# A change to a kernel

A Trainium2 kernel in raw Bass for eight cores. Each change is traced through the code before it is run; then its result is given, and at the end why.

## The inputs

From the reference program:

~~~python
D_MODEL = 1024
BATCH = 8
SEQ = 4096
DEPTH = 1
MIX_WIDTH = D_MODEL
ATT_HEAD_DIM = 64
ATT_HEADS = (MIX_WIDTH // 2) // ATT_HEAD_DIM
ATT_KV_HEADS = max(1, ATT_HEADS // 4)
ATT_GROUP = ATT_HEADS // ATT_KV_HEADS
ATT_SCALE = ATT_HEAD_DIM ** -0.5
WINDOW = 128
BLOCK = WINDOW
N_BUCKETS = 32
MAX_DISTANCE = 128
HG_DK = 128
HG_DV = 128
HG_HEADS = (MIX_WIDTH // 2) // HG_DV
CHUNK = 64
N_EXPERTS = 32
TOP_K = 4
D_FF = D_MODEL
SWIGLU_LIMIT = 7.0
SWIGLU_ALPHA = 1.702
EPS = 1e-5
ATT_Q = ATT_HEADS * ATT_HEAD_DIM
ATT_KV = ATT_KV_HEADS * ATT_HEAD_DIM
HG_K = HG_HEADS * HG_DK
HG_V = HG_HEADS * HG_DV
OUT_IN = ATT_Q + HG_V
IN_SIZES = (ATT_Q, ATT_KV, ATT_KV, HG_K, HG_K, HG_V, HG_V)
IN_COLS = sum(IN_SIZES)
IN_SPLITS = tuple(sum(IN_SIZES[:j + 1]) for j in range(len(IN_SIZES) - 1))
kernel_name = 'hymba_swa_sink_hgrn2_moe_adaln'
def setup_inputs(seed: int = 0) -> dict:
    key = jax.random.key(seed)
    ks = jax.random.split(key, 24)
    f32 = jnp.float32
    L = DEPTH
    def nrm(k, shape, scale):
        return scale * jax.random.normal(k, shape, f32)
    return {
        'x': nrm(ks[0], (BATCH, SEQ, D_MODEL), 1.0),
        'c': nrm(ks[1], (BATCH, D_MODEL), 1.0),
        'w_ada': nrm(ks[2], (L, D_MODEL, 6 * D_MODEL), 0.5 * D_MODEL ** -0.5),
        'b_ada': nrm(ks[3], (L, 6 * D_MODEL), 0.02),
        'g_mix': 1.0 + nrm(ks[4], (L, D_MODEL), 0.02),
        'w_in': nrm(ks[5], (L, D_MODEL, IN_COLS), D_MODEL ** -0.5),
        'b_in': nrm(ks[6], (L, IN_COLS), 0.02),
        'attn_sinks': nrm(ks[7], (L, ATT_HEADS), 0.5),
        'rel_bias': nrm(ks[8], (N_BUCKETS, ATT_HEADS), 0.5),
        'hg_lb': nrm(ks[9], (L + 1, HG_K), 1.0),
        'hg_norm_w': 1.0 + nrm(ks[10], (L, HG_DV), 0.02),
        'w_out': nrm(ks[11], (L, OUT_IN, D_MODEL), OUT_IN ** -0.5),
        'b_out': nrm(ks[12], (L, D_MODEL), 0.02),
        'g_ffn': 1.0 + nrm(ks[13], (L, D_MODEL), 0.02),
        'w_router': nrm(ks[14], (L, D_MODEL, N_EXPERTS), D_MODEL ** -0.5),
        'b_router': nrm(ks[15], (L, N_EXPERTS), 0.01),
        'w_gate_up': nrm(ks[16], (L, N_EXPERTS, D_MODEL, 2 * D_FF), D_MODEL ** -0.5),
        'b_gate_up': nrm(ks[17], (L, N_EXPERTS, 2 * D_FF), 0.02),
        'w_down': nrm(ks[18], (L, N_EXPERTS, D_FF, D_MODEL), D_FF ** -0.5),
        'b_down': nrm(ks[19], (L, N_EXPERTS, D_MODEL), 0.02),
        'g_final': 1.0 + nrm(ks[20], (D_MODEL,), 0.02),
    }
~~~

## The kernel

This version passes the check below. Parts that the changes do not touch are left out, as marked.

~~~python
import contextlib
import math
import numpy as np
import concourse.bass as bass
import concourse.mybir as mybir
from concourse.bass_utils import run_bass_kernel_spmd
F32 = mybir.dt.float32
BF16 = mybir.dt.bfloat16
AF = mybir.ActivationFunctionType
ALU = mybir.AluOpType
AX = mybir.AxisListType
D = 1024
NE = 32
EPS = 1e-5
ATT_SCALE = 64 ** -0.5
IN_COLS = 2816
NEG = -30000.0
PV_C, PV_GMIX, PV_GFFN, PV_BADA, PV_BIN, PV_BQ, PV_LB, PV_NW, PV_SINK, PV_BGU = 0, 8, 16, 24, 72, 94, 98, 106, 107, 111
NPV = PV_BGU + 512
TT = 256
STRIDE = 4096
NS = TT // 128
MAXT = 4 * 4096 // TT + NE // 2
# ... lines 24 to 27 left out
OP_NS = {"pe": 230, "act": 620, "dve": 700, "pool": 1270, "sp": 80}
LAT_NS = {"pe": 250, "act": 180, "dve": 120, "pool": 180, "sp": 0}
class Sched:
    STREAMS = ("pe", "act", "dve", "pool", "sp")
    def __init__(self):
        self.ops = {s: [] for s in self.STREAMS}
        self.last_write = {}
        self.readers = {}
        self.dma_counts = {}
        self.last_dma = {}
        self.recorded = []
    def add(self, stream, fn, r=(), w=(), dma=None, ns=None, lat=None, act_set=None):
# ... lines 40 to 44 left out
        op.stream, op.fn, op.dma, op.sig, op.tok = stream, fn, dma is not None, False, None
# ... lines 46 to 62 left out
        op.after = [d for d, raw in deps.values()]
# ... lines 64 to 68 left out
        for d, raw in deps.values():
            if d.dma or d.stream != stream or op.dma:
                need = True
            else:
                need = stream != "pe"
            if need:
                op.deps.append(d)
                d.sig = True
        for x in r:
            self.readers.setdefault(x, []).append(op)
        for x in w:
            self.last_write[x] = op
            self.readers[x] = []
        if op.dma:
            c = self.dma_counts.get(dma, 0) + 16
            self.dma_counts[dma] = c
            op.tok = (("dma", dma), c)
        self.ops[stream].append(op)
        return op
    def hop(self, op, user):
        if user.chain is op or (user.stream == op.stream == "pe"):
            return 0
        return op.lat
    def links(self):
        before = [sorted({d.n for d in op.after} | ({op.chain.n} if op.chain is not None else set())) for op in self.recorded]
        users = [[] for _ in before]
        for i, ids in enumerate(before):
            for d in ids:
                users[d].append(i)
        return before, users
    def place(self, before, after, hop, rank, sets):
# ... lines 100 to 107 left out
        for i, op in enumerate(ops):
            if left[i] == 0:
                ready[op.stream].append(i)
        while len(seq) < len(ops):
            best = None
            for s in self.STREAMS:
                t0 = free[s]
                for i in ready[s]:
                    start = max(t0, at[i])
                    if sets and s == "act" and ops[i].act_set is not None and ops[i].act_set != cur_set:
                        key = (start + 1300, rank[i], i, s)
                    else:
                        key = (start, rank[i], i, s)
                    if best is None or key < best:
# ... lines 122 to 129 left out
            ready[s].remove(i)
            seq.append(i)
            for u in after[i]:
                at[u] = max(at[u], end[i] + hop(i, u))
                left[u] -= 1
                if left[u] == 0:
                    ready[ops[u].stream].append(u)
        return seq, end
    def order(self, rounds):
        ops = self.recorded
        before, users = self.links()
        def hop(i, u):
            return self.hop(ops[i], ops[u])
        path = [0] * len(ops)
        for i in range(len(ops) - 1, -1, -1):
            path[i] = ops[i].ns + max([hop(i, u) + path[u] for u in users[i]], default=0)
        best = None
        rank = [-x for x in path]
        for r in range(rounds):
            seq, end = self.place(before, users, hop, rank, True)
            if best is None or max(end) < best[0]:
                best = (max(end), seq)
            if r + 1 < rounds:
                _, back = self.place(users, before, lambda i, u: hop(u, i), [-x for x in end], False)
                rank = [-x for x in back]
        self.ops = {s: [ops[i] for i in best[1] if ops[i].stream == s] for s in self.STREAMS}
        return best[0]
    def emit(self, nc, es, tag):
        for s in self.STREAMS:
            c = 0
            for op in self.ops[s]:
                if not op.dma and op.sig:
                    c += 1
                    op.tok = (("eng", s), c)
        keys = [("eng", s) for s in self.STREAMS] + [("dma", k) for k in self.dma_counts]
        sems = {}
        for k in keys:
            sems[k] = es.enter_context(nc.semaphore("%s_%s_%s" % (tag, k[0], k[1])))
        with nc.Block() as block:
            sched = self
            def run_stream(s, eng):
                waited = {}
                for op in sched.ops[s]:
                    need = {}
                    for d in op.deps:
                        k, v = d.tok
                        if k[0] == "dma" and k[1].startswith("T:"):
                            v = sched.dma_counts[k[1]]
                        if need.get(k, 0) < v:
                            need[k] = v
                    for k, v in need.items():
                        if waited.get(k, 0) < v:
                            eng.wait_ge(sems[k], v)
                            waited[k] = v
                    ins = op.fn(eng)
                    if op.dma:
                        ins.then_inc(sems[op.tok[0]], 16)
                    elif op.sig:
                        ins.then_inc(sems[op.tok[0]], 1)
                if s == "sp":
                    for k, c in sched.dma_counts.items():
                        if waited.get(("dma", k), 0) < c:
                            eng.wait_ge(sems[("dma", k)], c)
            @block.tensor
            def _(e):
                run_stream("pe", e)
            @block.scalar
            def _(e):
                run_stream("act", e)
            @block.vector
            def _(e):
                run_stream("dve", e)
            @block.gpsimd
            def _(e):
                run_stream("pool", e)
            @block.sync
            def _(e):
                run_stream("sp", e)
def moe(nc, keep, gt2bc, AB, pv, identb, cnt, pad, w_gu, w_dn, hs, ys):
    with contextlib.ExitStack() as es:
        def sb(name, shape, dt=F32):
            return es.enter_context(nc.sbuf_tensor(name, list(shape), dt))
        def sem(name):
            return keep.enter_context(nc.semaphore("m_" + name))
        NW = 3
        WG = [sb("WG%d" % i, [128, 8, 2 * D], BF16) for i in range(NW)]
        WD = [sb("WD%d" % i, [128, 8, D], BF16) for i in range(NW)]
        hrow = sb("hrow", [128, NS, D], BF16)
        hTm = sb("hTm", [128, 8, TT], BF16)
        aTm = sb("aTm", [128, 8, TT], BF16)
        GB = sb("GB", [128, 2, TT])
        UB = sb("UB", [128, 3, TT])
        SB_ = sb("SB", [128, 2, TT])
        XB = sb("XB", [128, 2, TT])
        Y = sb("Y", [128, NS, D])
        ZT = sb("ZT", [128, D], BF16)
        PG = [es.enter_context(nc.psum_tensor("pg%d" % i, [128, 512], F32)) for i in range(2)]
        PT = [es.enter_context(nc.psum_tensor("pt%d" % i, [128, 4, TT], BF16)) for i in range(2)]
        PD = [es.enter_context(nc.psum_tensor("pd%d" % i, [128, 512], F32)) for i in range(2 * NS)]
        zr, hld, hfree, hTr, tr_, gur, guf, gr, sgr, dv, actr, dr, yr, yst, wf = [
            sem(n) for n in ("zr", "hld", "hfree", "hTr", "tr", "gur", "guf", "gr", "sgr", "dv", "actr", "dr", "yr", "yst", "wf")]
        wl, wd, fl = [[sem("%s%d" % (n, i)) for i in range(NW + 1)] for n in ("wl", "wd", "fl")]
        def take(e, s, n=1):
            e.wait_ge(s, n).then_inc(s, -n)
        def free(e, v):
            h = v.val
            if isinstance(h, bass.RegisterHandles):
                h = h.handles[0]
            e.free_register(h)
        def each_tile(e, regs, ex, body):
            for reg, c in zip(regs, (NE + ex, 2 * NE + ex)):
                e.reg_load(reg, cnt[0:1, c:c + 1])
            with e.If_ne(regs[0], 0):
                with e.Fori(0, regs[0]) as i:
                    body(NS)
                free(e, i)
            e.end_ifs()
            with e.If_ne(regs[1], 0):
                body(1)
            e.end_ifs()
        def counts(e):
            return e.alloc_register("nfull"), e.alloc_register("nhalf")
        with nc.Block() as block:
            @block.sync
            def _(e):
                regs = counts(e)
                row = e.alloc_register("row")
                def load(ns):
                    w = ns * 128
                    take(e, hfree)
                    v = e.snap(row, min_val=0, max_val=NE * STRIDE - w)
                    e.dma_start(out=hrow[:, 0:ns, :], in_=hs[bass.DynSlice(v, w), :].rearrange("(s p) c -> p s c", p=128)).then_inc(hld, 16)
                    vc = e.get_value_cache()
                    free(e, vc.lookup(v * D))
                    free(e, vc.lookup(v * D * 2))
                    free(e, v)
                    e.reg_add(row, row, w)
                e.wait_ge(zr, 1)
                for ex in range(NE):
                    e.wait_ge(fl[ex % (NW + 1)], 16 * (ex // (NW + 1) + 1))
                    e.reg_mov(row, ex * STRIDE)
                    each_tile(e, regs, ex, load)
                take(e, hfree)
                e.dma_start(out=hrow[:, 0, :], in_=hs[0:128, :]).then_inc(hld, 16)
            def transposes(e):
                take(e, hld, 16)
                for sub in range(NS):
                    for kc in range(8):
                        ins = e.transpose(out=PT[kc // 4][:, kc % 4, sub * 128:(sub + 1) * 128], in_=hrow[:, sub, kc * 128:(kc + 1) * 128], identity=identb[:, :])
                ins.then_inc(tr_, 1)
            @block.tensor
            def _(e):
                regs = counts(e)
                e.wait_ge(zr, 1)
                transposes(e)
                for ex in range(NE):
                    W, WDs = WG[ex % NW], WD[ex % NW]
                    def body(ns):
                        w = ns * 128
                        take(e, hTr)
                        for c in range(8):
                            take(e, guf)
                            for gu in range(2):
                                for kc in range(8):
                                    ins = e.matmul(PG[c % 2][:, gu * w:(gu + 1) * w], lhsT=W[:, kc, c * 256 + gu:c * 256 + 256:2], rhs=hTm[:, kc, 0:w],
                                                   start=(kc == 0), stop=(kc == 7))
                            ins.then_inc(gur, 1)
                        transposes(e)
                        for kc in range(8):
                            take(e, actr)
                            for sub in range(ns):
                                for dh in range(2):
                                    ins = e.matmul(PD[sub * 2 + dh][:, :], lhsT=aTm[:, kc, sub * 128:(sub + 1) * 128],
                                                   rhs=WDs[:, kc, dh * 512:(dh + 1) * 512], start=(kc == 0), stop=(kc == 7))
                        ins.then_inc(dr, 1)
                    e.wait_ge(wl[ex % NW], 64 * (ex // NW + 1))
                    e.wait_ge(wd[ex % NW], 32 * (ex // NW + 1))
                    each_tile(e, regs, ex, body)
            def evict_T(e):
                take(e, tr_)
                for kc in range(8):
                    ins = e.activation(out=hTm[:, kc, :], in_=PT[kc // 4][:, kc % 4, :], func=AF.Identity,
                                       scale=AB[:, 16 + kc:17 + kc], bias=AB[:, 24 + kc:25 + kc])
                ins.then_inc(hTr, 1)
                e.sem_inc(hfree, 1)
            @block.scalar
            def _(e):
                regs = counts(e)
                row = e.alloc_register("yrow")
                e.reg_mov(row, 0)
                e.sem_inc(hfree, 1)
                evict_T(e)
                def body(ns):
                    w = ns * 128
                    for c in range(8):
                        take(e, gr)
                        e.activation(out=SB_[:, c % 2, 0:w], in_=GB[:, c % 2, 0:w], func=AF.Sigmoid, scale=1.702).then_inc(sgr, 1)
                    evict_T(e)
                    take(e, yr)
                    v = e.snap(row, min_val=0, max_val=MAXT * TT - w)
                    e.dma_start(out=ys[bass.DynSlice(v, w), :].rearrange("(s p) c -> p s c", p=128), in_=Y[:, 0:ns, :]).then_inc(yst, 16)
                    vc = e.get_value_cache()
                    free(e, vc.lookup(v * D))
                    free(e, vc.lookup(v * D * 4))
                    free(e, v)
                    e.reg_add(row, row, w)
                for ex in range(NE):
                    each_tile(e, regs, ex, body)
                e.wait_ge(yst, 16)
            @block.vector
            def _(e):
                regs = counts(e)
                e.sem_inc(guf, 2)
                e.sem_inc(yst, 16)
                for ex in range(NE):
                    def body(ns):
                        w = ns * 128
                        def mul_sig(c):
                            take(e, sgr)
                            e.tensor_tensor(out=XB[:, c % 2, 0:w], in0=GB[:, c % 2, 0:w], in1=SB_[:, c % 2, 0:w], op=ALU.mult).then_inc(dv, 1)
                        def act_out(c):
                            take(e, dv)
                            e.scalar_tensor_tensor(out=aTm[:, c, 0:w], in0=UB[:, c % 3, 0:w], scalar=8.0, in1=XB[:, c % 2, 0:w],
                                                   op0=ALU.min, op1=ALU.mult).then_inc(actr, 1)
                        for c in range(8):
                            bc = PV_BGU + ex * 16 + c * 2
                            if c >= 2:
                                act_out(c - 2)
                            take(e, gur)
                            e.tensor_scalar(GB[:, c % 2, 0:w], PG[c % 2][:, 0:w], pv[:, bc:bc + 1], 7.0, op0=ALU.add, op1=ALU.min).then_inc(gr, 1)
                            e.tensor_scalar(UB[:, c % 3, 0:w], PG[c % 2][:, w:2 * w], pv[:, bc + 1:bc + 2], -6.0, op0=ALU.add, op1=ALU.max).then_inc(guf, 1)
                            if c >= 1:
                                mul_sig(c - 1)
                        mul_sig(7)
                        act_out(6)
                        act_out(7)
                        take(e, yst, 16)
                        take(e, dr)
                        for sub in range(ns):
                            for dh in range(2):
                                ins = e.tensor_tensor(out=Y[:, sub, dh * 512:(dh + 1) * 512], in0=PD[sub * 2 + dh][:, :],
                                                      in1=gt2bc[:, dh * 512:(dh + 1) * 512], op=ALU.mult)
                        ins.then_inc(yr, 1)
                    each_tile(e, regs, ex, body)
                    e.sem_inc(wf, 1)
            @block.gpsimd
            def _(e):
                def load_w(ex):
                    b = ex % NW
                    for q in range(4):
                        e.dma_start(out=WG[b][:, 2 * q:2 * q + 2, :],
                                    in_=w_gu[ex, q * 256:(q + 1) * 256, :].rearrange("(k p) n -> p k n", p=128)).then_inc(wl[b], 16)
                    for q in range(2):
                        e.dma_start(out=WD[b][:, 4 * q:4 * q + 4, :],
                                    in_=w_dn[ex, q * 512:(q + 1) * 512, :].rearrange("(k p) n -> p k n", p=128)).then_inc(wd[b], 16)
                e.memset(hrow[:, 1, :], 0.0)
                e.memset(ZT[:, :], 0.0).then_inc(zr, 1)
                def fill(ex):
                    e.indirect_dma_start(out=hs, out_offset=bass.IndirectOffsetOnAxis(ap=pad[:, ex:ex + 1], axis=0),
                                         in_=ZT[:, :], in_offset=None).then_inc(fl[ex % (NW + 1)], 16)
                e.wait_ge(zr, 1)
                fill(0)
                for ex in range(NE):
                    if ex >= NW:
                        e.wait_ge(wf, ex - NW + 1)
                    load_w(ex)
                    if ex + 1 < NE:
                        fill(ex + 1)
def final(nc, keep, acc, ys, gfin, b_dn, cst, gt2bc, comb, W4a, IDa, POSa, adj, iota_e, out, SEQ):
    S = Sched()
    NB = 5
    NG = 5
    NT = SEQ // 128
    with contextlib.ExitStack() as es:
        def sb(name, shape, dt=F32):
            return es.enter_context(nc.sbuf_tensor(name, list(shape), dt))
        XF = sb("XF", [128, NB, D])
        G = sb("G", [128, NG * 4, D])
        OF = sb("OF", [128, 2, D])
        SQ = sb("SQf", [128, D], BF16)
        gfbc = sb("gfbc", [128, D])
        st = sb("st", [128, 3 * NB])
        OH = sb("OHf", [128, 4 * (NT - 1), NE])
        PF = sb("PF", [128, NT, 4])
        PI = sb("PI", [128, NT, 4], I32)
        bdn = sb("bdn", [32, D])
        idf = sb("idf", [128, 128])
        CT = sb("CTf", [32, 2, 128])
        PC = [es.enter_context(nc.psum_tensor("pc%d" % i, [128, 512], F32)) for i in range(2)]
        PF2 = [es.enter_context(nc.psum_tensor("pf%d" % i, [128, 512], F32)) for i in range(4)]
        S.add("sp", lambda e: e.dma_start(out=bdn[:, :], in_=b_dn), w=["bdn"], dma="bdn")
        S.add("sp", lambda e: e.dma_start(out=idf[:, :], in_=cst[:, 0:128]), w=["idf"], dma="idf")
        S.add("sp", lambda e: e.dma_start(out=gfbc[:, :], in_=gfin.partition_broadcast(128)), w=["gf"], dma="gf")
        def rows_of(t0, t1):
            n4 = 4 * (t1 - t0)
            oh = OH[:, 0:n4, :]
            ida, pf, pi, pos = [a[:, t0:t1, :].rearrange("p t k -> p (t k)") for a in (IDa, PF, PI, POSa)]
            pin = ["PI%d" % t for t in range(t0, t1)]
            S.add("dve", lambda e: e.tensor_tensor(out=oh, in0=iota_e.unsqueeze(1).to_broadcast([128, n4, NE]),
                                                   in1=ida.unsqueeze(2).to_broadcast([128, n4, NE]), op=ALU.is_equal), w=["OH"])
            S.add("dve", lambda e: e.tensor_tensor(out=oh, in0=oh, in1=adj[:, :].unsqueeze(1).to_broadcast([128, n4, NE]), op=ALU.mult),
                  r=["OH"], w=["OH"])
            S.add("dve", lambda e: e.tensor_reduce(out=pf, in_=oh, axis=AX.X, op=ALU.add), r=["OH"], w=["PF"])
            S.add("dve", lambda e: e.tensor_tensor(out=pi, in0=pf, in1=pos, op=ALU.add), r=["PF"], w=pin)
        def load(t):
            b = t % NB
            S.add("sp", lambda e: e.dma_start(out=XF[:, b, :], in_=acc[t * 128:(t + 1) * 128, :]), w=["X%d" % b], dma="x%d" % b)
        def gather(t):
            for k in range(4):
                gk = (t % NG) * 4 + k
                S.add("pool", lambda e, k=k, gk=gk: e.indirect_dma_start(out=G[:, gk, :], out_offset=None, in_=ys,
                                                                         in_offset=bass.IndirectOffsetOnAxis(ap=PI[:, t, k:k + 1], axis=0)),
                      r=["PI%d" % t], w=["G%d" % gk], dma="g%d" % gk)
        def bias(t):
            p = t % 2
            S.add("pe", lambda e: e.transpose(out=PC[p][0:32, 0:128], in_=comb[:, t, :], identity=idf[:, :]), r=["idf"], w=["pbc%d" % p])
            S.add("act", lambda e: e.copy(out=CT[:, p, :], in_=PC[p][0:32, 0:128]), r=["pbc%d" % p], w=["CT%d" % p])
            for dh in range(2):
                q = 2 * p + dh
                S.add("pe", lambda e, dh=dh, q=q: e.matmul(PF2[q][:, :], lhsT=CT[:, p, :], rhs=bdn[:, dh * 512:(dh + 1) * 512], start=True, stop=True),
                      r=["CT%d" % p, "bdn"], w=["pbf%d" % q])
# ... lines 451 to 465 left out
        def finish(t):
            b, o = t % NB, t % 2
            rstd = st[:, 3 * b + 2:3 * b + 3]
            S.add("dve", lambda e: e.scalar_tensor_tensor(out=OF[:, o, :], in0=XF[:, b, :], scalar=rstd, in1=gfbc[:, :], op0=ALU.mult, op1=ALU.mult),
                  r=["X%d" % b, "rt%d" % b, "gf"], w=["O%d" % o])
            S.add("act", lambda e: e.dma_start(out=out[t * 128:(t + 1) * 128, :], in_=OF[:, o, :]), r=["O%d" % o], w=["out%d" % t], dma="o%d" % o)
        rows_of(0, 1)
        rows_of(1, NT)
        S.add("dve", lambda e: e.tensor_tensor(out=bdn[:, :], in0=bdn[:, :], in1=gt2bc[0:32, :], op=ALU.mult), r=["bdn"], w=["bdn"])
        for t in range(min(NB, NT)):
            load(t)
# ... lines 477 to 489 left out
        finish(NT - 1)
        S.emit(nc, keep, "f")
def build(SEQ=4096):
    nc = bass.Bass("TRN2", target_bir_lowering=False)
    NGRP = SEQ // 1024
    def din(name, shape):
        return nc.dram_tensor(name, list(shape), F32, kind="ExternalInput").ap()
# ... lines 497 to 509 left out
    brt = din("brt", [1, NE])
    w_gu = din("w_gu", [NE, D, 2 * D])
    w_dn = din("w_dn", [NE, D, D])
    b_dn = din("b_dn", [NE, D])
    gfin = din("gfin", [1, D])
    out = nc.dram_tensor("out", [SEQ, D], F32, kind="ExternalOutput").ap()
    scr = nc.dram_tensor("scr", [8, 2, 256], F32, kind="Internal").ap()
    hs = nc.dram_tensor("hs", [NE * STRIDE, D], BF16, kind="Internal").ap()
    ys = nc.dram_tensor("ys", [MAXT * TT, D], F32, kind="Internal").ap()
    acc = nc.dram_tensor("acc", [SEQ, D], F32, kind="Internal").ap()
    S = Sched()
    lane_stack = []
    def A(stream, fn, r=(), w=(), dma=None, **kw):
        if lane_stack:
            lane_stack[-1].append((stream, fn, tuple(r), tuple(w), dma, kw))
        else:
            S.add(stream, fn, r=r, w=w, dma=dma, **kw)
    def record(*calls):
        lane_stack.append([])
        for f, *args in calls:
            f(*args)
        return lane_stack.pop()
    def weave(*lanes):
        lanes = [ln for ln in lanes if ln]
        pos = [0] * len(lanes)
        while True:
            live = [i for i in range(len(lanes)) if pos[i] < len(lanes[i])]
            if not live:
                break
            i = min(live, key=lambda j: pos[j] / len(lanes[j]))
            stream, fn, r, w, dm, kw = lanes[i][pos[i]]
            A(stream, fn, r=r, w=w, dma=dm, **kw)
            pos[i] += 1
    with contextlib.ExitStack() as keep, contextlib.ExitStack() as es:
        def sbk(name, shape, dt=F32):
            return keep.enter_context(nc.sbuf_tensor(name, list(shape), dt))
        def sb(name, shape, dt=F32):
            return es.enter_context(nc.sbuf_tensor(name, list(shape), dt))
        def psum(name, shape, dt=F32):
            return es.enter_context(nc.psum_tensor(name, list(shape), dt))
        NTOK = SEQ // 128
        NSL = SEQ // 512
        gt2bc = sbk("gt2bc", [128, D])
        pv = sbk("pv", [128, NPV])
        identb = sbk("identb", [128, 128], BF16)
        cnt = sbk("cnt", [1, 3 * NE], I32)
        W4a = sbk("W4a", [128, NTOK, 4])
        IDa = sbk("IDa", [128, NTOK, 4])
        POSa = sbk("POSa", [128, NTOK, 4])
        cst2t = sbk("cst2t", [128, 256])
        adj = sbk("adj", [128, NE])
        AB = sbk("AB", [128, 32])
        comb = sbk("comb", [128, NTOK, NE])
        pad = sbk("pad", [128, NE], I32)
        x1 = sb("x1", [128, 2, D])
        x3 = sb("x3", [128, 4, D])
        xn = sb("xn", [128, 2, D], BF16)
        hT = sb("hT", [128, 8, 512], BF16)
        hx = sb("hx", [128, 2, D], BF16)
        RING = 4
        ring = sb("ring", [128, RING, 8, 256], BF16)
        Wd = sb("Wd", [128, 8, D], BF16)
        HG = sb("HG", [128, 12, 512])
        G2 = sb("G2", [128, 9, 512])
        AT = sb("AT", [128, 2, 512])
        den = sb("den", [128, 2, 256])
        PTb = sb("PTb", [128, 4, 512], BF16)
        BS = sb("BS", [128, 7, 512], BF16)
        XSb = sb("XSb", [128, 4, 512], BF16)
        E = sb("E", [128, 2, 8, 128])
        xT = sb("xT", [128, 8, 128])
        rows = sb("rows", [1, D], BF16)
        bvb = sb("bvb", [128, 640])
        wr = sb("wr", [128, 8, NE])
        brbc = sb("brbc", [128, NE])
        ident32 = sb("ident32", [128, 128])
        maskb = sb("maskb", [128, 4, 128], BF16)
        sc0 = sb("sc0", [128, 512], BF16)
        utri = sb("utri", [128, 128], BF16)
        onesf = sb("onesf", [128, 128])
        onesb = sb("onesb", [128, 128], BF16)
        zt = sb("zt", [128, 128])
        modT = sb("modT", [128, 48])
        sm = sb("sm", [128, 40])
        relbt = sb("relbt", [32, 8])
        qT = sb("qT", [128, 4, 4, 128], BF16)
        kT = sb("kT", [128, 2, 640], BF16)
        vA = sb("vA", [128, 2, 5, 128], BF16)
        aT = sb("aT", [128, 4, 512], BF16)
        mTh = sb("mTh", [128, 4, 512], BF16)
        hiA = sb("hiA", [128, 2, 4, 512], BF16)
        KDT = sb("KDT", [128, 4, 128], BF16)
        state = sb("state", [128, 4, 128])
        ST = sb("ST", [128, 7, 128])
        statebf = sb("statebf", [128, 4, 128], BF16)
        SBF = sb("SBF", [128, 7, 128], BF16)
# ... lines 606 to 608 left out
        PB = [psum("pb%d" % i, [128, 512]) for i in range(7)]
        PBh = psum("pbh", [128, 1024], BF16)
        N0, N1, S0, AV, G0, G1, R0 = range(7)
        def pbn(i):
            return "pb%d" % i
        lbd, lb, oml, esink = sm[:, 8:12], sm[:, 12:16], sm[:, 16:20], sm[:, 20:24]
        def rings(n):
            c = [0]
            def nxt():
                c[0] += 1
                return (c[0] - 1) % n
            return nxt
        nb_next, gb_next, at_next, den_next, pt_next, ql_next, kl_next, xs_next, dq_next, e_next, eb_next, bc_next, w_next, qe_next = [
            rings(k) for k in (2, 2, 2, 2, 4, 2, 2, 4, 2, 2, 2, 1, RING, 2)]
        G2N = ["g2_%d" % i for i in range(9)]
        DQ0, E0, EB0, BC0, EK0, OS0 = 0, 2, 4, 6, 7, 8
        def dma(eng, out_, in_, r=(), w=(), key=None, **kw):
            A(eng, lambda e: e.dma_start(out=out_, in_=in_), r=r, w=w, dma=key, **kw)
        def v3(ap, c=4):
            return ap.rearrange("p (c q) -> p c q", c=c)
        def lowp(fn):
            def g(e):
                with nc.allow_low_precision("sum of masked terms with one non-zero, or small integers"):
                    return fn(e)
            return g
        def hg(i):
            return HG[:, i, :]
        def g2(i):
            return G2[:, i, :]
        HGN = ["hg%d" % i for i in range(12)]
        dma("sp", pv[:, :], pvec, w=["pv"], key="ld0", lat=14000)
        dma("sp", ident32[:, :], cst[:, 0:128], w=["id32"], key="ld1")
        dma("sp", g2(0), cst[:, 128:640], w=[G2N[0]], key="ld2")
# ... lines 642 to 647 left out
        dma("sp", bvb[:, :], rowsin[1:2, 0:640].partition_broadcast(128), w=["bvb"], key="ldp", lat=40000)
        A("pool", lambda e: e.memset(onesf[:, :], 1.0), w=["onesf"])
        A("pool", lambda e: e.memset(onesb[:, :], 1.0), w=["onesb"])
        A("pool", lambda e: e.memset(sc0[:, :], 1.0), w=["sc0"])
        A("pool", lambda e: e.memset(v3(sc0[:, :], 8)[:, :, 0:1], 0.0), r=["sc0"], w=["sc0"])
        A("pool", lambda e: e.memset(state[:, :, :], 0.0), w=["st%d" % h for h in range(4)])
        A("pool", lambda e: e.memset(statebf[:, :, :], 0.0), w=["sbf%d" % h for h in range(4)])
        A("pool", lambda e: e.memset(BS[:, :, :], 0.0), w=["bs%d" % i for i in range(7)])
        A("pool", lambda e: e.memset(zt[:, :], 0.0), w=["zt"])
        A("pool", lambda e: e.memset(selb[:, :, :], 0.0), w=["sel", "selsum"])
        A("dve", lambda e: e.tensor_copy(out=identb[:, :], in_=ident32[:, :]), r=["id32"], w=["identb"])
        A("dve", lambda e: e.tensor_copy(out=utri[:, :], in_=cst2t[:, 0:128]), r=["cst2"], w=["utri"])
        A("dve", lambda e: e.tensor_copy(out=maskb[:, :, :], in_=v3(g2(0))), r=[G2N[0]], w=["maskb"])
        bu_view = pv[:, PV_BGU:PV_BGU + 512].rearrange("p (q t) -> p q t", t=2)[:, :, 1:2]
        condR = G2[:, 3:5, :].rearrange("p a (b c) -> p (a b) c", c=128)
        for dup in range(2):
            A("act", lambda e, dup=dup: e.activation(out=condR[:, 4 * dup:4 * dup + 4, :],
                                                     in_=pv[:, PV_C + 4 * dup:PV_C + 4 * dup + 4].unsqueeze(2).to_broadcast([128, 4, 128]), func=AF.Silu),
              r=["pv"], w=[G2N[3 + dup]], act_set="silu")
        A("act", lambda e: e.activation(out=esink, in_=pv[:, PV_SINK:PV_SINK + 4], func=AF.Exp), r=["pv"], w=["esink"], act_set="ex")
        A("dve", lambda e: e.tensor_tensor(out=lbd, in0=pv[:, PV_LB:PV_LB + 4], in1=pv[:, PV_LB + 4:PV_LB + 8], op=ALU.subtract),
          r=["pv"], w=["lbd"])
        A("act", lambda e: e.activation(out=lb, in_=lbd, func=AF.Sigmoid), r=["lbd"], w=["lb"], act_set="sig")
        A("act", lambda e: e.activation(out=oml, in_=lbd, func=AF.Sigmoid, scale=-1.0), r=["lbd"], w=["oml"], act_set="sig")
        A("dve", lambda e: e.tensor_scalar(bu_view, bu_view, 1.0, None, op0=ALU.add), r=["pv"], w=["pv"])
        A("pe", lambda e: e.matmul(PB[S0][0:8, 0:510], lhsT=relbt[:, :], rhs=g2(1)[0:32, 0:510], start=True, stop=True),
          r=["relbt", G2N[1]], w=[pbn(S0)])
# ... lines 675 to 678 left out
        HIN = ["hiA0", "hiA1"]
# ... lines 680 to 691 left out
        dma("sp", gt1bc, bada[:, 2 * D:3 * D].partition_broadcast(128), w=[G2N[5], G2N[6]], key="bg1")
        dma("sp", gt2bc[:, :], bada[:, 5 * D:6 * D].partition_broadcast(128), w=["gt2bc"], key="bg2")
        ada_order = [1, 0, 2, 1, 0, 2, 1, 0, 2, 0, 2, 0]
        for wi in (1, 0, 2, 4, 3, 5):
            for hf in range(2):
# ... lines 697 to 699 left out
                elif nb_ == 1:
                    buf, bres = HG[:, 0:8, :], HGN[0:8]
                else:
                    buf, bres = Wd[:, :, :].rearrange("p a b -> p (a b)").bitcast(F32).rearrange("p (a b) -> p a b", b=512), ["Wd0", "Wd1"]
                c0 = wi * D + hf * 512
# ... lines 705 to 709 left out
                if wi in (2, 5):
                    dst, dn = (gt1bc, [G2N[5], G2N[6]]) if wi == 2 else (gt2bc[:, :], ["gt2bc"])
                    A("dve", lambda e, pb=pb, dst=dst, hf=hf: e.tensor_tensor(out=dst[:, hf * 512:(hf + 1) * 512], in0=PB[pb][:, :],
                                                                              in1=dst[:, hf * 512:(hf + 1) * 512], op=ALU.add),
                      r=[pbn(pb)] + dn, w=dn)
                else:
                    m0 = wi * 8 + hf * 4
                    A("dve", lambda e, pb=pb: e.tensor_tensor(out=v3(g2(7)), in0=v3(PB[pb][:, :]), in1=ident32[:, :].unsqueeze(1).to_broadcast([128, 4, 128]),
                                                              op=ALU.mult), r=[pbn(pb), "id32"], w=[G2N[7]])
                    A("dve", lambda e, m0=m0: e.tensor_reduce(out=modT[:, m0:m0 + 4], in_=v3(g2(7)), axis=AX.X, op=ALU.add), r=[G2N[7]], w=["mod%d" % wi])
            if wi not in (2, 5):
                A("dve", lambda e, wi=wi: e.tensor_tensor(out=modT[:, wi * 8:(wi + 1) * 8], in0=modT[:, wi * 8:(wi + 1) * 8],
                                                          in1=pv[:, PV_BADA + wi * 8:PV_BADA + (wi + 1) * 8], op=ALU.add),
                  r=["mod%d" % wi, "pv"], w=["mod%d" % wi], ns=150)
            if wi in (0, 3):
                dst, scw, gcol = (0, 1, PV_GMIX) if wi == 0 else (16, 4, PV_GFFN)
# ... lines 726 to 758 left out
        def stats(xt, xres, junk, jres, col, tag):
            c0 = sm[:, col:col + 1]
            A("act", lambda e: e.activation(out=junk, in_=xt, func=AF.Square, accum_out=c0), r=xres, w=jres + ["ss" + tag], ns=1250)
            A("act", lambda e: e.activation(out=c0, in_=c0, func=AF.Ln, scale=1.0 / D, bias=EPS), r=["ss" + tag], w=["ss" + tag], ns=200, act_set="ex")
            A("act", lambda e: e.activation(out=c0, in_=c0, func=AF.Exp, scale=-0.5), r=["ss" + tag], w=["ss" + tag], ns=200, act_set="ex")
            return c0
        def load_w(blk):
            k = w_next()
            dma("pool", ring[:, k, :, :], w_in[:, blk * 256:(blk + 1) * 256].rearrange("(kc p) n -> p kc n", p=128), w=["ring%d" % k], key="ring%d" % k, lat=6000)
            return k
        def fm(k, c0, pb):
            for kc in range(8):
                A("pe", lambda e, kc=kc: e.matmul(PB[pb][:, :], lhsT=ring[:, k, kc, c0:c0 + 128], rhs=hT[:, kc, :], start=(kc == 0), stop=(kc == 7)),
                  r=["ring%d" % k] + ["hT%d" % t for t in range(2)], w=[pbn(pb)])
        def nbank():
            return (N0, N1)[nb_next()]
        def gbank():
            return (G0, G1)[gb_next()]
# ... lines 777 to 895 left out
        def halves(ap, BL):
            q = ap.rearrange("p (n j) -> p n j", j=BL)
            return q[:, :, BL // 2:BL], q[:, :, 0:BL // 2]
        def hgrn(s, h):
            p = s % 2
            slot = h
            QF, GS, SG = hg(slot), hg(4 + slot), hg(8 + slot)
# ... lines 903 to 930 left out
            for l, (BL, off) in enumerate(((8, 0), (16, 8), (32, 16), (64, 32))):
# ... lines 932 to 944 left out
                else:
                    A("act", lambda e, dq=dq, ee=ee, BL=BL: e.activation(out=halves(g2(ee), BL)[0], in_=halves(g2(dq), BL)[0], func=AF.Exp),
                      r=[G2N[dq]], w=[G2N[ee] + "u", G2N[ee]], ns=420, act_set="ex")
                    A("act", lambda e, dq=dq, ee=ee, BL=BL: e.activation(out=halves(g2(ee), BL)[1], in_=halves(g2(dq), BL)[1], func=AF.Exp, scale=-1.0),
                      r=[G2N[dq]], w=[G2N[ee] + "d", G2N[ee]], ns=420, act_set="ex")
                    A("pool", lambda e, ee=ee, ql=ql, BL=BL: e.tensor_tensor(out=halves(BS[:, ql, :], BL)[0], in0=halves(QF, BL)[0], in1=halves(g2(ee), BL)[0], op=ALU.mult),
                      r=[QFn, G2N[ee]], w=["bs%d" % ql], ns=700)
                    A("dve", lambda e, ee=ee, kl=kl, BL=BL: e.tensor_tensor(out=halves(BS[:, kl, :], BL)[1], in0=halves(SG, BL)[1], in1=halves(g2(ee), BL)[1], op=ALU.mult),
# ... lines 953 to 958 left out
                xs = xs_next()
                xss.append(xs)
                A("dve", lambda e, pb=pb, l=l, xs=xs: e.tensor_tensor(out=v3(XSb[:, xs, :]), in0=v3(PB[pb][:, :]), in1=maskb[:, l, :].unsqueeze(1).to_broadcast([128, 4, 128]),
                                                                    op=ALU.mult), r=[pbn(pb), "maskb"], w=["xs%d" % xs])
            b0, b1 = gbank(), gbank()
            for c in range(8):
                i, hh = divmod(c, 2)
                pb = b0 if hh == 0 else b1
                A("pe", lambda e, i=i, hh=hh, pb=pb: e.matmul(PB[pb][:, i * 128:(i + 1) * 128], lhsT=KDT[hh * 64:(hh + 1) * 64, i, :],
                                                              rhs=hv[hh * 64:(hh + 1) * 64, i, :], start=True, stop=True),
                  r=["KDT", hn], w=[pbn(pb)], ns=100)
            for c in range(8):
                i, hh = divmod(c, 2)
                pb = b0 if hh == 0 else b1
                src, sn = (state[:, h, :], "st%d" % h) if c == 0 else (ST[:, c - 1, :], "ST%d" % (c - 1))
                dst, dn = (state[:, h, :], "st%d" % h) if c == 7 else (ST[:, c, :], "ST%d" % c)
                A("dve", lambda e, src=src, dst=dst, c=c, i=i, pb=pb: e.scalar_tensor_tensor(out=dst, in0=src, scalar=EB[:, c * 64 + 63:c * 64 + 64],
                                                                                            in1=PB[pb][:, i * 128:(i + 1) * 128], op0=ALU.mult, op1=ALU.add),
# ... lines 977 to 979 left out
            for i in range(4):
# ... lines 981 to 984 left out
                for hh in range(2):
                    c = 2 * i + hh
                    lhs, ln = (statebf[:, h, :], "sbf%d" % h) if c == 0 else (SBF[:, c - 1, :], "SBF")
                    A("pe", lambda e, i=i, hh=hh, c=c, lhs=lhs, pb=pb: e.matmul(PB[pb][:, i * 128 + hh * 64:i * 128 + (hh + 1) * 64], lhsT=lhs,
                                                                             rhs=QE[:, c * 64:(c + 1) * 64], start=False, stop=(hh == 1)),
# ... lines 990 to 996 left out
            A("act", lambda e: e.activation(out=OS, in_=OS, func=AF.Exp, scale=-0.5), r=[OSn], w=[OSn], act_set="ex")
            A("dve", lambda e, pb=pb: e.scalar_tensor_tensor(out=OS, in0=PB[pb][:, :], scalar=pv[:, PV_NW:PV_NW + 1], in1=OS, op0=ALU.mult, op1=ALU.mult),
              r=[pbn(pb), "pv", OSn], w=[OSn], ns=750)
            A("pool", lambda e: e.tensor_tensor(out=mTh[:, h, :], in0=OS, in1=GS, op=ALU.mult), r=[OSn, GSn], w=["mTh%d" % h], ns=1400)
        def outproj(s):
            for i in range(4):
                t = s * 4 + i
                dma("sp", x3[:, i, :], x[t * 128:(t + 1) * 128, :], w=["x3_%d" % i], key="xb%d" % i)
                for dh in range(2):
                    pb = nbank()
                    mms = [(aT[:, c, i * 128:(i + 1) * 128], Wd[:, c, dh * 512:(dh + 1) * 512], ["aT", "Wd0"]) for c in range(4)]
                    mms += [(mTh[:, h, i * 128:(i + 1) * 128], Wd[:, 4 + h, dh * 512:(dh + 1) * 512], ["mTh%d" % h, "Wd1"]) for h in range(4)]
                    mms += [(onesb[0:1, :], rows[0:1, dh * 512:(dh + 1) * 512], ["onesb", "rows0"])]
                    for n_, (l_, r_, res) in enumerate(mms):
                        A("pe", lambda e, l_=l_, r_=r_, pb=pb, st_=(n_ == 0), sp_=(n_ == len(mms) - 1): e.matmul(PB[pb][:, :], lhsT=l_, rhs=r_, start=st_, stop=sp_),
                          r=res, w=[pbn(pb)])
                    A("dve", lambda e, pb=pb, dh=dh, i=i: e.tensor_tensor(out=x3[:, i, dh * 512:(dh + 1) * 512], in0=PB[pb][:, :],
                                                                       in1=x3[:, i, dh * 512:(dh + 1) * 512], op=ALU.add),
                      r=[pbn(pb), "x3_%d" % i], w=["x3_%d" % i])
                dma("sp", acc[t * 128:(t + 1) * 128, :], x3[:, i, :], r=["x3_%d" % i], w=["acc%d" % t], key="ac%d" % i)
        LG, M8, NM, SMC, EX = rt[:, 0:32], rt[:, 32:40], rt[:, 40:41], rt[:, 41:42], rt[:, 44:48]
        OH, OW, RK = rt[:, 64:192], rt[:, 192:320], rt[:, 320:352]
        I8, POSI = iu[:, 0:8], iu[:, 8:12]
        iota_e, ebase = cst2t[:, 128:160], cst2t[:, 160:192]
        def ke(ap):
            return ap.rearrange("p (k e) -> p k e", k=4)
        def ek(ap):
            return ap.rearrange("p (k e) -> p e k", k=4)
        def overk(ap):
            return ap.unsqueeze(1).to_broadcast([128, 4, NE])
        def overe(ap):
            return ap.unsqueeze(2).to_broadcast([128, 4, NE])
        def router(t):
# ... lines 1030 to 1067 left out
            for k in range(4):
                A("pool", lambda e, k=k: e.indirect_dma_start(
                    out=hs, out_offset=bass.IndirectOffsetOnAxis(ap=POSI[:, k:k + 1], axis=0), in_=hx[:, b, :], in_offset=None),
                  r=[hxn, "POSI"], w=["hs_%d_%d" % (t, k)], dma="hx%d" % b, ns=1150)
        def routers(s):
            for i in range(4):
                router(s * 4 + i)
        def zeros(s):
            nz = (MAXT - 4 * SEQ // TT) // (NSL - 4)
            for j in range(4 * SEQ // TT + (s - 2) * nz, 4 * SEQ // TT + (s - 1) * nz):
                for q in range(NS):
                    dma("sp", ys[j * TT + q * 128:j * TT + (q + 1) * 128, :].rearrange("p (a c) -> p a c", c=128),
                        zt[:, :].unsqueeze(1).to_broadcast([128, 8, 128]), r=["zt", "kTm%d" % (s % 2)], key="zy%d" % s)
        def heads(s):
            for h in range(4):
                hgrn(s, h)
        norm_in(0)
        qkv(0)
        inproj(0, 0)
        late_setup()
        for s in range(NSL):
            lane_i = [(inproj, s, 1), (attention, s)]
            if s + 1 < NSL:
                lane_i += [(norm_in, s + 1), (qkv, s + 1), (inproj, s + 1, 0)]
            lane_r = [(zeros, s)] if 2 <= s < NSL - 2 else []
            if s > 0:
                lane_r += [(routers, s - 1)]
            weave(record((heads, s)), record(*lane_i), record(*lane_r))
            outproj(s)
        routers(NSL - 1)
        A("pe", lambda e: e.matmul(PB[R0][:, 0:NE], lhsT=onesb[:, :], rhs=selb[:, 1, :], start=True, stop=True), r=["onesb", "selsum"], w=[pbn(R0)])
        CN, NB, NH, NT, CU, P0, P1 = [x1[:, 1, j * NE:(j + 1) * NE] for j in range(7)]
        prow, spare = cst2t[:, 224:225], x1[:, 1, 7 * NE:7 * NE + 1]
        q3 = x1[:, 0, :].rearrange("p (e j) -> p e j", j=32)
        A("dve", lambda e: e.tensor_copy(out=CN, in_=PB[R0][:, 0:NE]), r=[pbn(R0)], w=["x1_1"])
        A("dve", lambda e: e.tensor_tensor(out=q3, in0=CN.unsqueeze(2).to_broadcast([128, NE, 32]),
                                           in1=cst2t[:, 192:224].unsqueeze(1).to_broadcast([128, NE, 32]), op=ALU.is_gt),
          r=["x1_1", "cst2"], w=["x1_0"])
        A("dve", lambda e: e.tensor_reduce(out=NT, in_=q3, axis=AX.X, op=ALU.add), r=["x1_0"], w=["x1_1"])
        A("dve", lambda e: e.tensor_reduce(out=NB, in_=q3[:, :, 1:32:2], axis=AX.X, op=ALU.add), r=["x1_0"], w=["x1_1"])
        A("dve", lambda e: e.scalar_tensor_tensor(out=NH, in0=NB, scalar=-2.0, in1=NT, op0=ALU.mult, op1=ALU.add), r=["x1_1"], w=["x1_1"])
        A("dve", lambda e: e.tensor_copy(out=cnt[:, :], in_=x1[0:1, 1, 0:3 * NE]), r=["x1_1"], w=["cnt"])
        A("dve", lambda e: e.tensor_tensor_scan(out=CU, data0=onesf[:, 0:NE], data1=NT, initial=0.0, op0=ALU.mult, op1=ALU.add),
          r=["x1_1", "onesf"], w=["x1_1"])
        A("dve", lambda e: e.tensor_tensor(out=CU, in0=CU, in1=NT, op=ALU.subtract), r=["x1_1"], w=["x1_1"])
        A("dve", lambda e: e.scalar_tensor_tensor(out=adj[:, :], in0=CU, scalar=128.0, in1=ebase, op0=ALU.mult, op1=ALU.subtract),
          r=["x1_1", "cst2"], w=["adj"])
        A("dve", lambda e: e.tensor_scalar(P1, CN, 4096.0, 4096.0, op0=ALU.is_lt, op1=ALU.mult), r=["x1_1"], w=["x1_1"])
        A("dve", lambda e: e.scalar_tensor_tensor(out=P1, in0=P1, scalar=-1.0, in1=ebase, op0=ALU.add, op1=ALU.add), r=["x1_1", "cst2"], w=["x1_1"])
        A("dve", lambda e: e.tensor_reduce(out=spare, in_=P1, axis=AX.X, op=ALU.max), r=["x1_1"], w=["x1_1"])
        A("dve", lambda e: e.tensor_scalar(P0, CN, prow, None, op0=ALU.add), r=["x1_1", "cst2"], w=["x1_1"])
        A("dve", lambda e: e.tensor_scalar(P1, P0, 4096.0, None, op0=ALU.is_lt), r=["x1_1"], w=["x1_1"])
        A("dve", lambda e: e.tensor_tensor(out=P0, in0=P0, in1=ebase, op=ALU.add), r=["x1_1", "cst2"], w=["x1_1"])
        A("dve", lambda e: e.tensor_scalar(P0, P0, spare, None, op0=ALU.subtract), r=["x1_1"], w=["x1_1"])
        A("dve", lambda e: e.tensor_tensor(out=P0, in0=P0, in1=P1, op=ALU.mult), r=["x1_1"], w=["x1_1"])
        A("dve", lambda e: e.tensor_scalar(pad[:, :], P0, spare, None, op0=ALU.add), r=["x1_1"], w=["pad"])
        S.order(12)
        S.emit(nc, keep, "a")
        es.close()
        moe(nc, keep, gt2bc, AB, pv, identb, cnt, pad, w_gu, w_dn, hs, ys)
        final(nc, keep, acc, ys, gfin, b_dn, cst, gt2bc, comb, W4a, IDa, POSa, adj, iota_e, out, SEQ)
    return nc
def _t5_bucket(dist):
    n = np.maximum(dist, 0)
    nf = np.maximum(n, 1).astype(np.float32)
    large = 16 + (np.log(nf / np.float32(16)) / np.float32(math.log(128 / 16)) * np.float32(16)).astype(np.int32)
    large = np.minimum(large, 31)
    return np.where(n < 16, n, large)
def _static_tables():
    oh = np.zeros((32, 2, 255), np.float32)
    neg = np.zeros((8, 2, 255), np.float32)
    for u in range(255):
        if u <= 127:
            oh[_t5_bucket(np.array(u)), 1, u] = 1.0
            neg[:, 0, u] = NEG
        else:
            oh[_t5_bucket(np.array(u - 127)), 0, u] = 1.0
            neg[:, 1, u] = NEG
    cst = np.zeros((128, 768), np.float32)
    cst[:, 640:768] = np.eye(128, dtype=np.float32)[::-1]
    cst[:, 0:128] = np.eye(128, dtype=np.float32)
    s = np.arange(128)[:, None]
    t = np.arange(128)[None, :]
    cst[:, 128:256] = ((s // 8 == t // 8) & (t >= s)).astype(np.float32)
    for li, BL in enumerate((16, 32, 64)):
        cst[:, 256 + li * 128:384 + li * 128] = ((s // BL == t // BL) & (t % BL >= BL // 2) & (s % BL < BL // 2)).astype(np.float32)
    cst2 = np.zeros((128, 256), np.float32)
# ... lines 1155 to 1178 left out
_NC_CACHE = {}
def run(inputs, SEQ=4096, cores=8):
# ... lines 1181 to 1192 left out
    shared = dict(
        w_ada=f(inputs["w_ada"])[0], w_in=w_in, bada=f(inputs["b_ada"]), rowsin=rowsin, relb=f(inputs["rel_bias"]), ohb=oh, negb=neg, cst=cst, cst2=cst2,
        w_out=f(inputs["w_out"])[0], w_router=f(inputs["w_router"])[0], brt=f(inputs["b_router"]).reshape(1, NE),
        w_gu=f(inputs["w_gate_up"])[0], w_dn=f(inputs["w_down"])[0], b_dn=f(inputs["b_down"])[0], gfin=f(inputs["g_final"]).reshape(1, D))
    in_maps = []
    for b in range(cores):
        m = dict(shared)
        m["x"] = np.ascontiguousarray(x[b, :SEQ])
        m["pvec"] = _pack_pvec(b, f(inputs["c"]), f(inputs["g_mix"]), f(inputs["b_ada"]), b_in, f(inputs["g_ffn"]), f(inputs["hg_lb"]),
                               f(inputs["hg_norm_w"]), f(inputs["attn_sinks"]), f(inputs["b_gate_up"]))
        in_maps.append(m)
    if SEQ not in _NC_CACHE:
        _NC_CACHE[SEQ] = build(SEQ)
    res = run_bass_kernel_spmd(_NC_CACHE[SEQ], in_maps, core_ids=list(range(cores)))
    return res
def kernel(**inputs):
    res = run(inputs, SEQ=4096, cores=8)
    return np.stack([np.asarray(r["out"], dtype=np.float32) for r in res.results], axis=0)
~~~

## The check

Each version is built for the chip and then run in the instruction-level simulator with its race detector on. The run must end, and the outputs must be finite and agree with the reference within bounds. A version can fail by a data race, a semaphore race, a deadlock, NaN or inf, wrong values, a read of memory that it has not written, or a refusal by the build. The simulator fills memory that was never written with NaN and refuses most reads of bytes that still belong to an earlier tile.

## Change 1, to the kernel above

~~~diff
--- before.py
+++ after.py
@@ -212,8 +212,11 @@
         def sem(name):
             return keep.enter_context(nc.semaphore("m_" + name))
         NW = 3
-        WG = [sb("WG%d" % i, [128, 8, 2 * D], BF16) for i in range(NW)]
-        WD = [sb("WD%d" % i, [128, 8, D], BF16) for i in range(NW)]
+        WG = [sb("WG0", [128, 8, 2 * D], BF16)]
+        WD = [sb("WD0", [128, 8, D], BF16)]
+        for i in range(1, NW):
+            WG.append(sb("WG%d" % i, [128, 8, 2 * D], BF16))
+            WD.append(sb("WD%d" % i, [128, 8, D], BF16))
         hrow = sb("hrow", [128, NS, D], BF16)
         hTm = sb("hTm", [128, 8, TT], BF16)
         aTm = sb("aTm", [128, 8, TT], BF16)
@@ -302,8 +305,10 @@
                                     ins = e.matmul(PD[sub * 2 + dh][:, :], lhsT=aTm[:, kc, sub * 128:(sub + 1) * 128],
                                                    rhs=WDs[:, kc, dh * 512:(dh + 1) * 512], start=(kc == 0), stop=(kc == 7))
                         ins.then_inc(dr, 1)
-                    e.wait_ge(wl[ex % NW], 64 * (ex // NW + 1))
-                    e.wait_ge(wd[ex % NW], 32 * (ex // NW + 1))
+                    loads = ex // NW + (1 if ex % NW else 0)
+                    if loads:
+                        e.wait_ge(wl[ex % NW], 64 * loads)
+                        e.wait_ge(wd[ex % NW], 32 * loads)
                     each_tile(e, regs, ex, body)
             def evict_T(e):
                 take(e, tr_)
@@ -392,7 +397,8 @@
                 for ex in range(NE):
                     if ex >= NW:
                         e.wait_ge(wf, ex - NW + 1)
-                    load_w(ex)
+                    if ex:
+                        load_w(ex)
                     if ex + 1 < NE:
                         fill(ex + 1)
 def final(nc, keep, acc, ys, gfin, b_dn, cst, gt2bc, comb, W4a, IDa, POSa, adj, iota_e, out, SEQ):
@@ -561,15 +567,18 @@
         AB = sbk("AB", [128, 32])
         comb = sbk("comb", [128, NTOK, NE])
         pad = sbk("pad", [128, NE], I32)
+        WG0 = es.enter_context(nc.sbuf_tensor("WGf", [128, 8, 2 * D], BF16))
+        WD0 = es.enter_context(nc.sbuf_tensor("WDf", [128, 8, D], BF16))
+        flat = WG0[:, :, :].rearrange("p a b -> p (a b)")
+        HG = flat[:, 0:12288].bitcast(F32).rearrange("p (a b) -> p a b", b=512)
+        hT = flat[:, 12288:16384].rearrange("p (a b) -> p a b", b=512)
+        ring = WD0[:, :, :].rearrange("p a b -> p (a b)").rearrange("p (r a b) -> p r a b", a=8, b=256)
         x1 = sb("x1", [128, 2, D])
         x3 = sb("x3", [128, 4, D])
         xn = sb("xn", [128, 2, D], BF16)
-        hT = sb("hT", [128, 8, 512], BF16)
         hx = sb("hx", [128, 2, D], BF16)
         RING = 4
-        ring = sb("ring", [128, RING, 8, 256], BF16)
         Wd = sb("Wd", [128, 8, D], BF16)
-        HG = sb("HG", [128, 12, 512])
         G2 = sb("G2", [128, 9, 512])
         AT = sb("AT", [128, 2, 512])
         den = sb("den", [128, 2, 256])
@@ -1095,6 +1104,12 @@
             weave(record((heads, s)), record(*lane_i), record(*lane_r))
             outproj(s)
         routers(NSL - 1)
+        for q in range(4):
+            dma("pool", WG0[:, 2 * q:2 * q + 2, :], w_gu[0, q * 256:(q + 1) * 256, :].rearrange("(k p) n -> p k n", p=128),
+                w=HGN[4 * q:4 * q + 4] if q < 3 else ["hT0", "hT1"], key="wg%d" % q)
+        for q in range(2):
+            dma("pool", WD0[:, 4 * q:4 * q + 4, :], w_dn[0, q * 512:(q + 1) * 512, :].rearrange("(k p) n -> p k n", p=128),
+                w=["ring%d" % (2 * q), "ring%d" % (2 * q + 1)], key="wd%d" % q)
         A("pe", lambda e: e.matmul(PB[R0][:, 0:NE], lhsT=onesb[:, :], rhs=selb[:, 1, :], start=True, stop=True), r=["onesb", "selsum"], w=[pbn(R0)])
         CN, NB, NH, NT, CU, P0, P1 = [x1[:, 1, j * NE:(j + 1) * NE] for j in range(7)]
         prow, spare = cst2t[:, 224:225], x1[:, 1, 7 * NE:7 * NE + 1]
~~~

### Trace

1. The hunks in order.
   - Hunk 1 (`moe` allocation): WG and WD are interleaved, WG0, WD0, WG1, WD1, WG2, WD2, and still come first in the stack.
   - Hunk 2 (`moe` PE): the wait targets on `wl` and `wd` become `64 * loads` and `32 * loads`, with no wait when `loads` is 0.
   - Hunk 3 (`moe` gpsimd): `load_w(0)` goes away.
   - Hunk 4 (`build` allocation): `WGf` and `WDf` open at the head of `es`. HG and hT become views of `WGf`, and ring becomes a view of `WDf`. The three old tensors go.
   - Hunk 5 (after `routers(NSL - 1)`): six pool DMAs bring expert 0's weights into `WGf` and `WDf`, under keys wg0 to wg3 and wd0 to wd1.

2. View shapes. `WGf` is 8 * 2048 = 16384 bf16 per partition, 32768 bytes. `flat[:, 0:12288]` is 24576 bytes, which is 6144 fp32, or 12 slots of 512. `flat[:, 12288:16384]` is 4096 bf16, or 8 x 512, the old hT. `WDf` is 8192 bf16, or 4 x 8 x 256, the old ring. The removed tensors were 24576 + 8192 + 16384 = 49152 bytes and the new ones are 32768 + 16384 = 49152, so phase "a" does not grow. The moe total is also the same set of tensors.

3. Legality of the views. The bitcast starts at element 0 of a row of 16384 bf16, so the row step is 8192 fp32 and the start stays 4-byte aligned. The kernel already does the same kind of chain on `Wd[...]`, `.bitcast(F32).rearrange(...)`; here the operand is a slice that is contiguous within each row, and an even offset and even row step leave nothing fractional. Printed users such as `HG[:, i, :]`, `HG[:, 0:8, :]`, `ring[:, k, :, :]` and `hT[:, kc, :]` only index. Partitions still come from dim 0 in every view. Closed on the printed users.

4. Does `WG0` in `moe` lie on the bytes of `WGf`? Before `WGf` stand only `sbk` tensors, the last printed being `pad`. `es.close()` runs before `moe`, and `moe` opens a new stack whose first two tensors are WG0 and WD0, with the sizes of `WGf` and `WDf`, in the same order. Had WG1 and WG2 followed WG0, WD0 would have landed 65536 bytes further on; the interleaving of hunk 1 prevents that. `S.emit(nc, keep, "a")` puts only semaphores in `keep`. Lines 606 to 608 are left out; they presumably hold `rt`, `iu` and `selb`, and even a kept tensor there would lie after `WDf`, not before it. The base address therefore matches, given allocation in scope order.

5. Which old names cover the bytes each new DMA writes? One row of k is 2048 bf16.
   - q=0 writes k rows 0 and 1, bf16 0 to 4095. One HG slot is 1024 bf16, so these are slots 0 to 3, and `HGN[0:4]` is declared.
   - q=1 writes 4096 to 8191, slots 4 to 7, `HGN[4:8]`.
   - q=2 writes 8192 to 12287, slots 8 to 11, `HGN[8:12]`.
   - q=3 writes 12288 to 16383, which is hT, declared as hT0 and hT1. `fm` reads `"hT%d" % t for t in range(2)`, the same two.
   - WD q=0 writes k 0 to 3, 4096 bf16; one ring slot is 2048, so ring0 and ring1. q=1 covers ring2 and ring3.
   Each byte range has exactly its own names.

6. Can `S.order` move a weight DMA ahead of the last reader? The DMAs are recorded after the last `outproj` and `routers`, with `lane_stack` empty, so they go straight to `S.add`. Each is a writer of names whose readers sit in `self.readers`; `hgrn` reads QF, GS and SG under names such as `QFn` and `GSn`, and the setup loads use `HGN[0:8]`. `if d.dma or d.stream != stream or op.dma: need = True` makes every such dependency a semaphore wait. The list scheduler releases an operation only when `left` reaches 0. The definitions of `QFn` and `SGn`, and the hT writers in `norm_in`, are in left-out lines, as are the lines of `add` that fill `deps`, so this rests on the names being the HGN and hT ones. The same names already had to guard each slot's reuse from slice to slice, across engines.

7. Does anything after those DMAs use the old views? The tail of phase "a" uses `x1`, `onesb`, `onesf`, `selb`, `cst2t`, `PB[R0]`, `cnt`, `adj` and `pad`. None is in `WGf` or `WDf`. The body of `router` is left out; its printed views are `rt`, `iu` and `hx`. It is also recorded before the new DMAs, so any named use of HG would be ordered.

8. Are the DMAs finished before PE of `moe` reads WG0 without a wait? In `emit`, the sp stream ends with `for k, c in sched.dma_counts.items()` and `eng.wait_ge(sems[("dma", k)], c)`. Each of wg0 to wg3, wd0 and wd1 has count 16. The Trainium skill's page on DMA says that the full increment of 16 means that all data has landed, and that a cast during DMA needs the GpSimd queue; these fp32 to bf16 loads are on "pool". The block of phase "a" ends after sp's waits, and moe's block follows; `pad`, `cnt` and the `hs` scatters already cross that boundary. PE's first weight read is thus ordered.

9. Wait values by hand, NW = 3. Loads now run for ex = 1 to 31.
   - ex=0: loads 0, no wait, WG0 from phase "a".
   - ex=1 and 2: loads = 0 + 1, waits 64 and 32; one load each on buffers 1 and 2.
   - ex=3: loads = 1 + 0, wait 64 on `wl[0]`; `load_w(3)` is the first to increment it.
   - ex=4: loads = 1 + 1 = 2, wait 128; loads 1 and 4.
   - ex=15: 5, from loads 3, 6, 9, 12, 15.
   - ex=30: 10, from loads 3 to 30 by 3. ex=31: 10 + 1 = 11, from loads 1 to 31 by 3.
   Every target equals the total posted, so a wait is met only when all of them have landed. The next load on that buffer waits for `wf`, so it cannot fill an earlier count.

10. Buffer reuse for expert 3. Pool does `e.wait_ge(wf, 1)` before `load_w(3)`. DVE increments `wf` after expert 0's tiles, each of which took `dr`, which PE raises on its last down matmul of the tile; the gate and up matmuls precede it in PE order. With no tiles for expert 0, PE reads nothing of WG0. No overwrite of live weights.

11. Did the removed `load_w(0)` carry anything else? It had only `wl[0]` and `wd[0]` increments. `fill(0)` still follows `zr`, and `fill(1)` still comes in trip 0, before `load_w(1)`. sp's waits on `fl` are unchanged, so there is no cycle.

12. Does a read through WG0 of bytes written through `WGf` count as another tensor's data? These are raw allocations, with no release instruction, and the bytes have been written. The Trainium skill does not say how the simulator treats a read across tensor scopes. Reading across scopes is the one unusual thing here; no printed line poisons the bytes. In space, six semaphores are added: final takes 5 + 3 + 5 + 20 + 2 = 35 and moe 15 + 12 = 27, beside those of phase "a".

13. Weighing. No certain fault was found. The riskiest new access is PE's unwaited read of WG0 at expert 0. It is closed by sp's final `wait_ge` over `dma_counts` and by the matching allocation order WG0, WD0 after the kept tensors. What remains is hidden resource names and the simulator's view of reused addresses. The forecast is that the version passes.

Verdict before the run: it passes the check (chance of passing: 84 in 100).

### Result

The version read memory that it had not written, or went out of bounds.

~~~text
RuntimeError: Attempt to read data for sbuf tensor WG0 (id: 61) accessed memory that's potentially conflicting with
  - WGf (line 570, 
~~~

## Trying a fix

The read goes through tensor WG0, id 61, opened by `moe`. The conflicting owner is WGf, opened at line 570; the text is cut after that. `es.close()` ends WGf's scope, and `sb("WG0", ...)` opens a different tensor on the same bytes. With `load_w(0)` gone nothing writes them through WG0, so the first gate/up matmul of expert 0 reads bytes still owned by WGf. Matching addresses, argued in step 4, do not carry ownership across. WD0 over WDf has the same slip, later. The repair must keep one tensor from load to matmul. A stack of its own for WGf and WDf, closed after `moe`, and passing both tensors in does that; `keep` itself would hold 49152 bytes through `final`.

~~~diff
--- before.py
+++ after.py
@@ -206,5 +206,5 @@
             def _(e):
                 run_stream("sp", e)
-def moe(nc, keep, gt2bc, AB, pv, identb, cnt, pad, w_gu, w_dn, hs, ys):
+def moe(nc, keep, gt2bc, AB, pv, identb, cnt, pad, w_gu, w_dn, hs, ys, WG0, WD0):
     with contextlib.ExitStack() as es:
         def sb(name, shape, dt=F32):
@@ -213,6 +213,6 @@
             return keep.enter_context(nc.semaphore("m_" + name))
         NW = 3
-        WG = [sb("WG0", [128, 8, 2 * D], BF16)]
-        WD = [sb("WD0", [128, 8, D], BF16)]
+        WG = [WG0]
+        WD = [WD0]
         for i in range(1, NW):
             WG.append(sb("WG%d" % i, [128, 8, 2 * D], BF16))
@@ -547,5 +547,5 @@
             A(stream, fn, r=r, w=w, dma=dm, **kw)
             pos[i] += 1
-    with contextlib.ExitStack() as keep, contextlib.ExitStack() as es:
+    with contextlib.ExitStack() as keep, contextlib.ExitStack() as wts, contextlib.ExitStack() as es:
         def sbk(name, shape, dt=F32):
             return keep.enter_context(nc.sbuf_tensor(name, list(shape), dt))
@@ -568,6 +568,6 @@
         comb = sbk("comb", [128, NTOK, NE])
         pad = sbk("pad", [128, NE], I32)
-        WG0 = es.enter_context(nc.sbuf_tensor("WGf", [128, 8, 2 * D], BF16))
-        WD0 = es.enter_context(nc.sbuf_tensor("WDf", [128, 8, D], BF16))
+        WG0 = wts.enter_context(nc.sbuf_tensor("WGf", [128, 8, 2 * D], BF16))
+        WD0 = wts.enter_context(nc.sbuf_tensor("WDf", [128, 8, D], BF16))
         flat = WG0[:, :, :].rearrange("p a b -> p (a b)")
         HG = flat[:, 0:12288].bitcast(F32).rearrange("p (a b) -> p a b", b=512)
@@ -1140,5 +1140,6 @@
         S.emit(nc, keep, "a")
         es.close()
-        moe(nc, keep, gt2bc, AB, pv, identb, cnt, pad, w_gu, w_dn, hs, ys)
+        moe(nc, keep, gt2bc, AB, pv, identb, cnt, pad, w_gu, w_dn, hs, ys, WG0, WD0)
+        wts.close()
         final(nc, keep, acc, ys, gfin, b_dn, cst, gt2bc, comb, W4a, IDa, POSa, adj, iota_e, out, SEQ)
     return nc
~~~

Expert 0 now reads the very tensors that the six DMAs wrote, so the owner of the bytes and the reader agree for both weights. Phase "a" and `moe` hold the same bytes as before, and `wts.close()` frees 49152 bytes before `final`. Scopes still close innermost first. The wait counts are untouched. The remaining risk is an ordering fault behind the first, resting on resource names in left-out lines; the same names already guarded reuse, so it weighs little. Chance of passing: 88 in 100.

The patched version passed the check.

The run confirms that one tensor from load to matmul satisfies the check; the patched version was not run on a chip. The patch cures the ownership fault and adds no wait. With matching bases the instructions likely stay as they were, so on a chip the patch would change nothing: it only quiets the check. It gives up no part of the change. "nothing writes them through WG0" holds only until `load_w(3)`, which writes `WG[0]`. The forecast's ordering argument rests on left-out names, as it says.

## Why change 1 failed

The rule that decides the case is the check's own: the simulator refuses most reads of bytes that still belong to an earlier tile. Bytes belong to the tensor that they were written through, and an equal address does not hand them to a new one.

Before the change, `load_w(0)` wrote expert 0's weights through the same `WG[0]` and `WD[0]` that PE read, and PE waited for 64 on `wl[0]` and 32 on `wd[0]`. Neither buffer depended on what an earlier scope had left behind.

On a chip only addresses count. If both tensors have the same base, as the allocation order suggests, the phase "a" DMAs have landed by sp's final `wait_ge`, and the values would be right (not run). On that reading only the checker objects.

The trace in hindsight. Step 12 went wrong. It asked the deciding question, whether a read through WG0 of bytes written through `WGf` counts as another tensor's data, and closed it with "no printed line poisons the bytes". That was the absence of a rule, while the statement of the check already supplies one. The printed code shows a new tensor whose first access is a read.

Step 4 argues matching addresses only, and step 8's "PE's first weight read is thus ordered" covers time only. Step 13 put the two together and called the unwaited read of WG0 closed, but neither makes the bytes data of the new tensor. It listed "the simulator's view of reused addresses" as open, yet gave 84. Step 12 also called the cross-scope read the one unusual thing, which should have weighed more.

The wait targets of step 9 and the slot ranges of step 5 recount correctly. The patched version leaves both as they are, and it passed.

To carry over. When a change preloads data in one allocation scope and reads it through a new tensor placed at the same address after the first scope closes, check that the new tensor itself has a writer before its first read; equal addresses and a completed semaphore wait do not satisfy this simulator.
